# A change to a kernel

A Trainium2 kernel in raw Bass. Each change is traced through the code before it is run; then its result is given, and at the end why.

## The inputs

From the reference program:

~~~python
D_MODEL = 1024
BATCH = 1
SEQ = 256
DEPTH = 2
DEC_BATCH = 8
DEC_SEQ = 8
PAST_LEN = 256
PAGE_SIZE = 128
HEAD_DIM = 64
N_HEADS = (D_MODEL // 2) // HEAD_DIM
KV_HEADS = 2
IDX_HEADS = 8
IDX_DIM = 64
TOPK_MAX = 256
Q_BLOCK = 128
HG_KDIM = 128
HG_VDIM = 128
HG_HEADS = (D_MODEL // 2) // HG_VDIM
HG_CHUNK = 64
D_FF = 2816
P_DIM = 256
ROPE_THETA = 10000.0
EPS = 1e-6
ATT_WIDTH = N_HEADS * HEAD_DIM
HG_WIDTH = HG_HEADS * HG_VDIM
MIX_WIDTH = ATT_WIDTH + HG_WIDTH
SPLITS = (ATT_WIDTH, KV_HEADS * HEAD_DIM, KV_HEADS * HEAD_DIM,
          IDX_HEADS * IDX_DIM, IDX_DIM, IDX_HEADS,
          HG_HEADS * HG_KDIM, HG_HEADS * HG_KDIM, HG_WIDTH, HG_WIDTH)
IN_WIDTH = sum(SPLITS)
kernel_name = 'hymba_hgrn2_dsa_macaron_step'
_drawn_inputs = setup_inputs
def setup_inputs(seed: int = 0) -> dict:
    key = jax.random.key(seed)
    k = jax.random.split(key, 32)
    n_pages = PAST_LEN // PAGE_SIZE
    n_used = DEC_BATCH * n_pages
    n_pool = n_used + max(1, n_used // 4)
    page_table = jax.random.permutation(k[8], n_pool)[:n_used].reshape(DEC_BATCH, n_pages).astype(jnp.int32)
    d = D_MODEL
    return {
        'x_prompt': _normal(k[0], (BATCH, SEQ, d), 1.0),
        'x_sample': _normal(k[1], (DEC_BATCH, DEC_SEQ, d), 1.0),
        'p_prompt': _normal(k[2], (DEPTH, BATCH, SEQ, P_DIM), 1.0),
        'p_sample': _normal(k[3], (DEPTH, DEC_BATCH, DEC_SEQ, P_DIM), 1.0),
        'cache_k': _normal(k[4], (DEPTH, n_pool, PAGE_SIZE, KV_HEADS, HEAD_DIM), 1.0),
        'cache_v': _normal(k[5], (DEPTH, n_pool, PAGE_SIZE, KV_HEADS, HEAD_DIM), 1.0),
        'cache_idx_k': _normal(k[6], (DEPTH, n_pool, PAGE_SIZE, IDX_DIM), 1.0),
        'state_hgrn': _normal(k[7], (DEPTH, DEC_BATCH, HG_HEADS, HG_KDIM, HG_VDIM), 1.0),
        'page_table': page_table,
        'n_f1_pre': _gain(k[9], (DEPTH, d)),
        'n_f1_post': _gain(k[10], (DEPTH, d)),
        'w_f1_gate': _normal(k[11], (DEPTH, d, D_FF), d ** -0.5),
        'w_f1_up': _normal(k[12], (DEPTH, d, D_FF), d ** -0.5),
        'w_f1_down': _normal(k[13], (DEPTH, D_FF, d), D_FF ** -0.5),
        'n_mix_pre': _gain(k[14], (DEPTH, d)),
        'n_mix_post': _gain(k[15], (DEPTH, d)),
        'w_in': _normal(k[16], (DEPTH, d, IN_WIDTH), d ** -0.5),
        'hg_lb_logits': _normal(k[17], (DEPTH, HG_HEADS * HG_KDIM), 0.5),
        'hg_norm': _gain(k[18], (DEPTH, HG_VDIM)),
        'w_out': _normal(k[19], (DEPTH, MIX_WIDTH, d), MIX_WIDTH ** -0.5),
        'n_f2_pre': _gain(k[20], (DEPTH, d)),
        'n_f2_post': _gain(k[21], (DEPTH, d)),
        'w_f2_gate': _normal(k[22], (DEPTH, d, D_FF), d ** -0.5),
        'w_f2_up': _normal(k[23], (DEPTH, d, D_FF), d ** -0.5),
        'w_f2_down': _normal(k[24], (DEPTH, D_FF, d), D_FF ** -0.5),
        'n_ple_pre': _gain(k[25], (DEPTH, d)),
        'n_ple_post': _gain(k[26], (DEPTH, d)),
        'w_ple_proj': _normal(k[27], (DEPTH, P_DIM, d), P_DIM ** -0.5),
        'w_ple_gate': _normal(k[28], (DEPTH, d, d), d ** -0.5),
    }
def setup_inputs(seed=0):
    import zlib
    import numpy as np
    out = dict(_drawn_inputs(seed))
    spreads = {}
    factors = {'n_f2_pre': 3.059, 'n_f2_post': 3.668, 'n_ple_pre': 17.627, 'n_ple_post': 3.544}
    for name, (base, spread) in spreads.items():
        noise = np.random.default_rng([zlib.crc32(name.encode()), seed]).standard_normal(out[name].shape)
        drawn = base * np.exp(spread * noise) if base else spread * noise
        out[name] = jnp.asarray(drawn.astype(out[name].dtype))
    for name, factor in factors.items():
        out[name] = (out[name] * factor).astype(out[name].dtype)
    return out
~~~

## The kernel

This version passes the check below. Parts that the changes do not touch are left out, as marked.

~~~python
import numpy as np
import concourse.bass as bass
from concourse import mybir
from contextlib import ExitStack
F32 = mybir.dt.float32
F32R = mybir.dt.float32r
U8 = mybir.dt.uint8
I32 = mybir.dt.int32
ALU = mybir.AluOpType
ACT = mybir.ActivationFunctionType
AX = mybir.AxisListType
P = 128
LAYERS = 2
DM, KT = 1024, 8
TP, TS = 256, 64
T = TP + TS
SEQS, STEP = 8, 8
# ... lines 18 to 23 left out
HG = 4
# ... lines 25 to 74 left out
AUXD = _order(["r_tok", "rot_iq0", "rot_iq1", "rot_iq2", "rot_iq3", "iwT", "iwrow", "score_s",
# ... lines 76 to 98 left out
def constants():
# ... lines 100 to 145 left out
    own = np.zeros((TS, SEQS), f)
# ... lines 147 to 150 left out
EARLY = ["identity", "mean_model"]
def tables():
# ... lines 153 to 155 left out
    late = np.concatenate([np.pad(a, ((0, P - a.shape[0]), (0, 0))) for n, a in c.items() if n not in EARLY], 1)
# ... lines 157 to 165 left out
        self.sem = ctx.enter_context(nc.semaphore(name))
        self.name = name
        self.before, self.each, _ = totals.get(name, (0, 0, 0))
# ... lines 169 to 172 left out
class Counts:
    def __init__(self):
        self.in_layer, self.times = 0, 1
    def inc(self, sig, by=1):
        sig.seen[self.in_layer] += by * self.times
        return sig.sem, by
def build(nc, A, O, totals):
    ctx = ExitStack()
    counts = Counts()
    signals = {}
    def sig(name):
        signals[name] = Signal(nc, ctx, name, totals)
        return signals[name]
    def once(s):
        return counts.inc(s, 1)
    def dma(s):
        return counts.inc(s, 16)
    with ctx:
# ... lines 191 to 206 left out
        late = [n for n in consts if n not in EARLY and n != "level_masks"]
        early_table, late_table = (place(name, [P, sum(consts[n].shape[1] for n in names)])
# ... lines 209 to 240 left out
        iw_mask = place("iw_mask", [P, 4, TS])
        score0, score1 = place("score0", [P, 128]), place("score1", [P, 256])
        score_s = place("score_s", [TS, PADS + KEYS_S])
        assert cursor[0] - ffn_small >= 4 * 6 * T
        kv_tok = place("kv_tok", [P, 3, 256])
        ik_tok, iw_tok = place("ik_tok", [P, 3, 128]), place("iw_tok", [P, 3, NH])
        r_tok = place("r_tok", [P, 3])
        iwT = place("iwT", [NH, TS])
# ... lines 249 to 271 left out
        att_p, att_s = place("att_p", [P, 2, HG, P]), place("att_s", [TS, HG, TS])
        work_at = cursor[0]
        decay = [place(f"decay{i}", [P, HG, T]) for i in range(2)]
# ... lines 275 to 280 left out
        v_pages = place("v_pages", [P, 16, P])
# ... lines 282 to 294 left out
        s_mid = place("s_mid", [P, HG, P], at=cache_at + 4 * 7 * HG * P)
        key_tok = place("key_tok", [P, 3, HG, P], at=cache_at)
        v_own = place("v_own", [TS, 2, SEQS, P], at=cache_at + 4 * 3 * HG * P)
        probs_s = place("probs_s", [P, 4, KEYS_S], at=shared + 4 * HG * T)
# ... lines 299 to 304 stand in the diff
        caches_in, states_in, embeddings_in = sig("caches_in"), sig("states_in"), sig("embeddings_in")
        y_scaled = sig("y_scaled")
        slot_hi_ready, slot_lo_ready = sig("slot_hi_ready"), sig("slot_lo_ready")
        u_lo_ready = sig("u_lo_ready")
# ... lines 309 to 311 left out
        tile_done = sig("tile_done")
        pair_read = sig("pair_read")
        mix_read = sig("mix_read")
# ... lines 315 to 323 left out
        square_ready, square_added, ms_ready = sig("square_ready"), sig("square_added"), sig("ms_ready")
        inv_ready, r_post_ready = sig("inv_ready"), sig("r_post_ready")
        gate_scaled, gate_acted, hidden_ready = sig("gate_scaled"), sig("gate_acted"), sig("hidden_ready")
        ple_y_ready = sig("ple_y_ready")
        auxd_done, auxd_read = sig("auxd_done"), sig("auxd_read")
# ... lines 329 to 339 left out
        o_ready, inv_o_ready, r_o_ready = sig("o_ready"), sig("inv_o_ready"), sig("r_o_ready")
        state_decayed, states_done = sig("state_decayed"), sig("states_done")
        masked, exped, normed = sig("masked"), sig("exped"), sig("normed")
        attended = sig("attended")
        stored = sig("stored")
        y_stored = sig("y_stored")
        final_turned, final_copied = sig("final_turned"), sig("final_copied")
# ... lines 347 to 353 stand in the diff
        ADDS = KT - 2
        def sums_before(j):
            return max(1, j - 4)
        class Chain:
# ... lines 358 to 374 left out
        def _(sp):
            counts.in_layer = 0
            def load(L, n, parts, i=None):
                before = n - 2 if i is None else n
                if LOADS[before][0] in SPLIT_KINDS:
                    v = slot_lo_ready.at(L, splits_before(before) + 1 if before >= 0 else before + 1)
                    sp.wait_ge(slot_lo_ready.sem, v if i is None else v + (i * 2 - 2))
                else:
                    sp.wait_ge(tile_done.sem, tile_done.at(L, TILES_BEFORE[n - 1]))
                apart(sp)
                for dst, src in parts:
                    sp.dma_start(dst, src).then_inc(*dma(slot_in[n % 2]))
            def w(name, L):
                return A[name][bass.ds(L, 1)]
            def cols(name, L, at, n, kt=KT):
                return w(name, L)[:, :, at:at + n].rearrange("a (k p) n -> p (a k) n", p=P)
            def ffn(L, which):
# ... lines 392 to 401 left out
                counts.times = FT // 2 - 1
# ... lines 403 to 406 left out
                counts.times = KT // 2
# ... lines 408 to 414 left out
                counts.times = 1
            sp.dma_start(tokens[:, 0:2, :], A["x_prompt"].rearrange("a (t p) d -> p (a t) d", p=P)
                         ).then_inc(*dma(tokens_in))
            sp.dma_start(tokens[0:TS, 2, :], A["x_sample"].rearrange("b t d -> (b t) d")
                         ).then_inc(*dma(tokens_in))
            sp.dma_start(early_table[:, :], A["early"]).then_inc(*dma(early_in))
            sp.dma_start(rows_a[:, :], A["rows_a"]).then_inc(*dma(early_in))
            sp.dma_start(rows_b[:, :], A["rows_b"]).then_inc(*dma(early_in))
            counts.in_layer = 1
            with sp.Fori(0, LAYERS) as L:
# ... lines 425 to 443 left out
                sp.dma_start(p_tok[:, 0:2, :], w("p_prompt", L).rearrange("l a (t p) d -> p (l a t) d", p=P)
                             ).then_inc(*dma(embeddings_in))
                sp.dma_start(p_tok[0:TS, 2, :], w("p_sample", L).rearrange("l b t d -> (l b t) d")
                             ).then_inc(*dma(embeddings_in))
                for n in range(16):
                    sp.dma_start(k_pages[:, n, :], pool_k[bass.ds(pages[n], 1)].rearrange("a t d -> t (a d)")
                                 ).then_inc(*dma(caches_in))
                mix_load("kv", 0, [(slot_of("kv", 0, 256), cols("w_in", L, C_K, 256))])
                for n in range(16):
                    for twice in range(2):
                        sp.dma_start(i_pages[:, n, twice, :],
                                     pool_i[bass.ds(pages[n], 1)].rearrange("a t d -> t (a d)")
                                     ).then_inc(*dma(caches_in))
# ... lines 457 to 461 left out
                for n in range(16):
                    sp.dma_start(v_pages[:, n, :], pool_v[bass.ds(pages[n], 1)].rearrange("a t d -> t (a d)")
                                 ).then_inc(*dma(states_in))
                st = w("state_hgrn", L).rearrange("l b h d e -> d (l b) h e")
                for b in range(0, SEQS, 2):
                    sp.dma_start(state[:, b:b + 2], st[:, b:b + 2]).then_inc(*dma(states_in))
# ... lines 468 to 486 left out
            sp.dma_start(O["y_prompt"].rearrange("a (t p) d -> p (a t) d", p=P), yt[:, 0:2, :]
                         ).then_inc(*dma(y_stored))
            sp.dma_start(O["y_sample"].rearrange("b t d -> (b t) d"), yt[0:TS, 2, :]
                         ).then_inc(*dma(y_stored))
# ... lines 491 to 493 left out
        def _(pool):
            counts.in_layer = 0
            ch = Chain(pool, pool_steps)
            ch(pool.memset(kv_tok[:, :, :], 0.0))
            ch(pool.memset(ik_tok[:, :, :], 0.0))
            pool.wait_ge(constants_in.sem, 16 * N_CONST)
# ... lines 500 to 518 left out
            def hidden_rest(L, which):
                m = FT * (which - 1)
                counts.times = FT // 2
                with pool.Fori(0, FT // 2) as i:
                    for half in range(2):
                        pool.wait_ge(gate_acted.sem, gate_acted.at(L, m + half + 1) + i * 2)
                        apart(pool)
                        pool.wait_ge(pair_read.sem, pair_read.at(L, m + half + 1) + i * 2)
# ... lines 527 to 534 left out
                        pool.tensor_tensor(hidden_lo[:, at, :].rearrange("p a t -> p (a t)"),
                                           hidden_tmp[:, half, :],
                                           hidden_hi[:, at, :].bitcast(F32).rearrange("p a t -> p (a t)"),
                                           ALU.subtract).then_inc(*once(hidden_ready))
                counts.times = 1
                ch.n += 2 * (FT // 2 - 1)
            def squares_of_y(L, stage):
                pool.wait_ge(msx_ready.sem, msx_ready.at(L, stage + 1))
                apart(pool)
                add_squares(L, stage, square_ready, square_added, sumsq, ADDS)
# ... lines 545 to 558 left out
            def store(L, dst, src, rearrange):
                pool.dma_start(dst, src).then_inc(*dma(stored))
            counts.in_layer = 1
            with pool.Fori(0, LAYERS) as L:
                ch.enter(L)
# ... lines 564 to 569 stand in the diff
                apart(pool)
                rope_tokens(kv_tok[:, :, 0:128], None, 2)
                pool.wait_ge(mix_read.sem, mix_read.at(L, MIX_LAST["ikiw"]))
                apart(pool)
# ... lines 574 to 577 left out
                for name, src in (("k", kv_tok[:, :, 0:128]), ("v", kv_tok[:, :, 128:256]),
# ... lines 579 to 587 left out
                    pool.dma_start(d, src[:, 0:2]).then_inc(*dma(stored))
                    pool.dma_start(e, src[0:TS, 2]).then_inc(*dma(stored))
                pool.wait_ge(hg_dve.sem, hg_dve.at(L, HGD["scan"]))
                apart(pool)
                for n, h in enumerate(LEVELS):
# ... lines 593 to 595 left out
                    src, dst = level_view(hb, h), level_view(decay[n % 2], h)
# ... lines 597 to 603 left out
                for a, b in (((0, TP), CHUNK), ((TP, T), STEP)):
                    for hh in range(HG):
                        v = hb[:, hh, a[0]:a[1]].rearrange("p (c s) -> p c s", s=b)
                        d = decay[1][:, hh, a[0]:a[1]].rearrange("p (c s) -> p c s", s=b)
                        ins = pool.tensor_tensor(d, v[:, :, b - 1:b].to_broadcast(list(v.shape)), v, ALU.subtract)
                ins.then_inc(*once(diff_ready))
                pool.wait_ge(mix_read.sem, mix_read.at(L, MIX_LAST["hi"]))
                apart(pool)
                def own_values(h):
                    vv = v_tok[0:TS, 2, h * P:(h + 1) * P].rearrange("p (a e) -> p a e", a=1)
                    oo = own_seq[:, :].rearrange("p (b a) -> p b a", a=1)
                    pool.tensor_tensor(v_own[:, h % 2], vv.to_broadcast([TS, SEQS, P]),
                                       oo.to_broadcast([TS, SEQS, P]), ALU.mult).then_inc(*once(v_own_ready))
# ... lines 617 to 620 left out
                for h in range(HG):
                    pool.wait_ge(auxa_done.sem, auxa_done.at(L, AUXA[f"o{h}"] + 1))
                    apart(pool)
                    last = decay[0][:, h, TP + STEP - 1::STEP].rearrange("p (b a) -> p b a", a=1)
                    pool.tensor_tensor(state[:, :, h, :], state[:, :, h, :], last.to_broadcast([P, SEQS, P]),
                                       ALU.mult).then_inc(*once(state_decayed))
                for h in (2, 3):
                    pool.wait_ge(auxd_done.sem, auxd_done.at(L, AUXD[f"state_s{h - 2}b"] + 1))
# ... lines 629 to 632 left out
                pool.dma_start(O["hgrn_prompt"][bass.ds(L, 1)].rearrange("l a h d e -> d (l a h) e"),
                               s_end[:, :, :]).then_inc(*dma(stored))
                pool.wait_ge(states_done.sem, states_done.at(L, 2))
                apart(pool)
                pool.dma_start(O["hgrn_sample"][bass.ds(L, 1)].rearrange("l b h d e -> d (l b h) e"),
                               state[:, :, :, :].rearrange("p b h e -> p (b h) e")).then_inc(*dma(stored))
# ... lines 639 to 647 left out
            counts.in_layer = 2
        @block.scalar
        def _(act):
            counts.in_layer = 0
            ch = Chain(act, act_steps)
# ... lines 653 to 662 stand in the diff
                for j in range(KT):
                    act.wait_ge(x_ready.sem, x_ready.at(L, stage * KT + j + 1 - KT))
                    apart(act)
# ... lines 666 to 674 left out
            def split_hi(L, n, i=None):
                size = split_size(n)
                full = slot_in[n % 2]
# ... lines 678 to 685 left out
            def tiles_out(L, kind, stage):
                per = dict(down1=1, out=2, down2=1)[kind]
                for j in range(KT):
                    act.wait_ge(tile_done.sem, tile_done.at(L, tile_at(kind, j // per, j % per) + 1))
# ... lines 690 to 697 left out
                    act.activation(sq[:, j % 4, :], ps[:, 4 + j % 2, 0:T], ACT.Square
                                   ).then_inc(*once(square_ready))
# ... lines 700 to 705 left out
            def ple_square(L, j):
                act.wait_ge(pair_read.sem, pair_read.at(L, 2 * FT + j + 1))
# ... lines 708 to 710 left out
                act.activation(sq[:, j % 4, :], y[:, j, :], ACT.Square).then_inc(*once(square_ready))
# ... lines 712 to 720 left out
            def ffn(L, which):
# ... lines 722 to 724 left out
                def split_next(n, i=None):
                    v = tile_done.at(L, t0 + n + 1)
                    act.wait_ge(tile_done.sem, v if i is None else v + i * 2)
# ... lines 728 to 755 left out
            with act.Fori(0, LAYERS) as L:
# ... lines 757 to 776 left out
                act.wait_ge(mix_read.sem, mix_read.at(L, MIX_LAST["hf"]))
# ... lines 778 to 780 left out
                act.wait_ge(mix_read.sem, mix_read.at(L, MIX_LAST["hq"]))
# ... lines 782 to 804 left out
                act.activation(decay[0][:, :, :], hb[:, :, :], ACT.Ln).then_inc(*once(hg_exp))
                act.wait_ge(auxd_done.sem, auxd_done.at(L, AUXD["score_s"] + 1))
                apart(act)
                for n, h in enumerate(LEVELS):
                    act.wait_ge(diff_ready.sem, diff_ready.at(L, n + 1))
                    c = T if 2 * h <= STEP else TP
                    act.activation(decay[n % 2][:, :, 0:c], decay[n % 2][:, :, 0:c], ACT.Exp
# ... lines 812 to 814 left out
                act.activation(decay[0][:, :, :], hb[:, :, :], ACT.Exp).then_inc(*once(decay_ready))
                act.wait_ge(diff_ready.sem, diff_ready.at(L, n + 1))
                act.activation(decay[1][:, :, :], decay[1][:, :, :], ACT.Exp).then_inc(*once(decay_ready))
# ... lines 818 to 828 left out
                act.wait_ge(inv_o_ready.sem, inv_o_ready.at(L, 1))
                act.activation(decay[1][:, 0, :], decay[1][:, 0, :], ACT.Sqrt).then_inc(*once(r_o_ready))
# ... lines 831 to 846 left out
                act.wait_ge(mix_read.sem, mix_read.at(L, MIX_LAST["hgate"]))
                act.activation(hgate[:, :, :], hgate[:, :, :], ACT.Silu).then_inc(*once(hg_exp))
                for k in range(3):
                    m = TOK_TILES[k][1]
                    auxa(L, f"pTs{k}", probsT_s[0:m, k, :, :],
# ... lines 852 to 870 left out
                ple_square(L, KT - 1)
                root(L, 4, inv_ready, inv_post[:, :], r_post[:, :], r_post_ready)
            counts.in_layer = 2
        @block.vector
# ... lines 875 to 880 stand in the diff
            dve.wait_ge(turned.sem, KT + 1)
            dve.tensor_copy(gains[:, :, :, :].rearrange("p a l k -> p (a l k)"), ps[:, 0, 320:448]
                            ).then_inc(*once(turned_read))
# ... lines 884 to 895 left out
            ch(dve.reciprocal(bounds_tmp[:, 4, :], bounds_tmp[:, 3, :]))
            for a in (1, 2):
                ch(dve.tensor_tensor(bounds_tmp[:, a, :], bounds_tmp[:, a, :], bounds_tmp[:, 4, :], ALU.mult))
# ... lines 899 to 905 stand in the diff
                dve.sem_inc(*once(s))
            dve.sem_inc(*counts.inc(x_ready, KT))
            dve.wait_ge(constants_in.sem, 16 * N_CONST)
            ch(dve.tensor_copy(level_masks[:, :, :], masks_in[:, :, :]))
            dve.sem_inc(*once(setup_done))
            def norm_in(L, stage):
                dve.wait_ge(msx_ready.sem, msx_ready.at(L, stage + 1))
                ch(dve.tensor_scalar(inv_pre[:, :], ps[:, 7, 0:T], EPS, None, ALU.add))
                dve.reciprocal(inv_pre[:, :], inv_pre[:, :]).then_inc(*once(invx_ready))
            def split_lo(L, n, i=None):
# ... lines 916 to 919 left out
                dve.tensor_tensor(slot_lo[n % 2][:, 0:size], slots[n % 2][:, 0:size],
                                  slot_hi[n % 2][:, 0:size].bitcast(F32), ALU.subtract
                                  ).then_inc(*once(slot_lo_ready))
# ... lines 923 to 928 left out
            def norm_out(L, stage, norm, u_norm=None):
                dve.wait_ge(ms_ready.sem, ms_ready.at(L, stage + 1))
                ch(dve.tensor_scalar(inv_post[:, :], ps[:, 6, 0:T], EPS, None, ALU.add))
                dve.reciprocal(inv_post[:, :], inv_post[:, :]).then_inc(*once(inv_ready))
# ... lines 933 to 951 left out
            def ffn(L, which):
# ... lines 953 to 958 left out
                def step(n, i=None, split=True):
                    h = n % 2
                    dve.wait_ge(tile_done.sem, at(tile_done, t0 + n + 1, i))
                    apart(dve)
                    dve.wait_ge(hidden_ready.sem, at(hidden_ready, m + n - 1, i))
# ... lines 964 to 966 left out
                    dve.tensor_tensor(up_out[:, h, :], ps[:, 2 * h + 1, 0:T], r_pre[:, :], ALU.mult
                                      ).then_inc(*once(pair_read))
                    if split:
                        split_lo(L, n0 + n + 2, i)
                    dve.wait_ge(pair_read.sem, at(pair_read, m + n + 1, i))
# ... lines 972 to 985 left out
                counts.times = FT // 2 - 2
# ... lines 987 to 989 left out
                counts.times = 1
# ... lines 991 to 996 left out
            def mix_tile(L, kind, i, k):
                n = tile_at(kind, i, k)
                dve.wait_ge(tile_done.sem, tile_done.at(L, n + 1))
                apart(dve)
                return ps[:, (n - tile_at("iq", 0)) % 2, :]
            def auxd(L, name):
                k = AUXD[name]
# ... lines 1004 to 1009 left out
            def own(s, L, n):
                dve.wait_ge(s.sem, s.at(L, n))
                apart(dve)
            def rope_feature(L, raw, dst, dst_s, j, name):
# ... lines 1014 to 1019 left out
                dve.tensor_tensor(dst_s[:, :, j, :], a, b, ALU.add).then_inc(*once(auxd_read))
                own(auxd_read, L, AUXD[name] + 1)
# ... lines 1022 to 1027 left out
            counts.in_layer = 1
            with dve.Fori(0, LAYERS) as L:
                ch.enter(L)
                own(x_ready, L, 0)
# ... lines 1032 to 1036 left out
                                  ).then_inc(*once(gain_ready))
                split_lo(L, 0)
                for j in range(KT):
                    rest_of_u(L, 0, 0, j)
# ... lines 1041 to 1046 stand in the diff
                apart(dve)
                def feature_tile(kind, i, k, dst):
                    bank = mix_tile(L, kind, i, k)
                    dve.tensor_tensor(dst[:, 2 * i + k, :], bank[:, 0:T], r_pre[:, :], ALU.mult
                                      ).then_inc(*once(mix_read))
# ... lines 1052 to 1057 left out
                dve.tensor_copy(r_tok[0:TS, 2:3], bank[0:TS, 2:3]).then_inc(*once(auxd_read))
                own(auxd_read, L, AUXD["r_tok"] + 1)
                feature_tile("iq", 1, 0, raw_iq)
                feature_tile("iq", 1, 1, raw_iq)
                for t, (_, m) in enumerate(TOK_TILES):
                    bank = mix_tile(L, "kv", 0, t)
                    dve.tensor_scalar(kv_tok[0:m, t, :], bank[0:m, 0:256], r_tok[0:m, t:t + 1], None, ALU.mult
                                      ).then_inc(*once(mix_read))
                    rope_feature(L, raw_iq, iq, iq_s, t, f"rot_iq{t}")
                rope_feature(L, raw_iq, iq, iq_s, 3, "rot_iq3")
                for t, (_, m) in enumerate(TOK_TILES):
# ... lines 1069 to 1071 left out
                    dve.tensor_scalar(ik_tok[0:m, t, 0:64], bank[0:m, 0:64], r_tok[0:m, t:t + 1], None, ALU.mult
                                      ).then_inc(*once(mix_read))
# ... lines 1074 to 1077 left out
                dve.tensor_copy(iwT[:, :], bank[0:NH, 0:TS]).then_inc(*once(auxd_read))
                bank = auxd(L, "iwrow")
                dve.tensor_tensor(iw_mask[:, :, :],
                                  bank[:, 0:TS].rearrange("p (a t) -> p a t", a=1).to_broadcast([P, 4, TS]),
                                  own_token[:, :, :], ALU.mult).then_inc(*once(auxd_read))
# ... lines 1083 to 1094 left out
                for t in (1, 0):
                    score, fill, keys = fills[t]
                    order = [0, 1, 4, 5, 2, 3, 6, 7] if t else range(NH)
                    for m, h in enumerate(order):
# ... lines 1099 to 1106 left out
                        if m == NH - 1:
                            mark(f"score{t}", ins)
                            own(scored, L, EV[f"score{t}"])
# ... lines 1110 to 1113 left out
                ch.add(dve.tensor_copy(score_s[:, PADS:PADS + PAST], bank[0:TS, 0:PAST]))
                dve.tensor_tensor(score_s[:, PADS + PAST:], bank[0:TS, PAST:KEYS_S], causal_s[:, :], ALU.add
                                  ).then_inc(*once(auxd_read))
# ... lines 1117 to 1134 left out
                for n in range(6):
# ... lines 1136 to 1138 left out
                    dve.tensor_scalar(v_tok[0:m, t, 256 * i:256 * i + 256], bank[0:m, 0:256],
                                      r_tok[0:m, t:t + 1], None, ALU.mult).then_inc(*once(mix_read))
# ... lines 1141 to 1161 left out
                dve.tensor_tensor(att_s[:, :, :], b[0:TS, 0:HG * TS].rearrange("p (h t) -> p h t", h=HG),
                                  identity[0:TS, 0:TS].rearrange("p (a t) -> p a t", a=1).to_broadcast([TS, HG, TS]),
                                  ALU.mult).then_inc(*once(big_read_dve))
                n += 1
                def products(lv):
# ... lines 1167 to 1172 left out
                    e, s = level_view(decay[lv % 2], h), level_view(scaled[lv % 2], h)
# ... lines 1174 to 1176 left out
                def keep(lv):
                    own(big_read_dve, L, BIGD_BEFORE(LEVEL_BIG[lv][0]))
                    for c, k in enumerate(LEVEL_BIG[lv]):
# ... lines 1180 to 1184 left out
                        else:
                            m = level_masks[0:TS, lv, 0:TS].rearrange("p (a t) -> p a t", a=1)
                            dve.copy_predicated(att_s[:, :, :], m.to_broadcast([TS, HG, TS]),
                                                b[0:TS, 0:HG * TS].rearrange("p (h t) -> p h t", h=HG)
# ... lines 1189 to 1194 left out
                own(big_read_dve, L, BIGD_BEFORE(BIG["att"]))
# ... lines 1196 to 1198 left out
                ch(dve.tensor_tensor(hq[:, :, :], hq[:, :, :], decay[0][:, :, :], ALU.mult))
                dve.wait_ge(decay_ready.sem, decay_ready.at(L, nl + 2))
                apart(dve)
                dve.tensor_tensor(scaled[0][:, :, :], hk[:, :, :], decay[1][:, :, :], ALU.mult
                                  ).then_inc(*once(att_ready))
                own(att_ready, L, 1)
                feature_tile("hgate", 0, 0, hgate)
                bank = auxd(L, "state0")
                dve.tensor_copy(s_mid[:, :, :].rearrange("p h e -> p (h e)"), bank).then_inc(*once(auxd_read))
                own(auxd_read, L, AUXD["state0"] + 1)
                bank = auxd(L, "state1")
                for h in range(HG):
                    ins = dve.scalar_tensor_tensor(out=s_end[:, h, :], in0=s_mid[:, h, :],
                                                   scalar=decay[0][:, h, TP - 1:TP],
                                                   in1=bank[:, h * P:(h + 1) * P], op0=ALU.mult, op1=ALU.add)
                ins.then_inc(*once(auxd_read))
                own(auxd_read, L, AUXD["state1"] + 1)
                dve.sem_inc(*once(states_done))
                feature_tile("hgate", 0, 1, hgate)
                top_rounds(score_s[:, :], ROUNDS_S - 2, TS)
                top_mask(score_s[:, :])
                dve.tensor_tensor(score_s[:, PADS + PAST:], score_s[:, PADS + PAST:], causal_s[:, :], ALU.add
                                  ).then_inc(*once(att_ready))
                own(att_ready, L, 2)
                feature_tile("hgate", 1, 0, hgate)
# ... lines 1224 to 1231 stand in the diff
                    for half in range(2):
                        bank = auxd(L, f"state_s{h}{'ab'[half]}")
# ... lines 1234 to 1239 stand in the diff
                    bank = auxd(L, f"r_o{h}")
                    dve.scalar_tensor_tensor(out=o_hg[:, h, :], in0=o_hg[:, h, :], scalar=bound[:, 2, 0:1],
                                             in1=bank[:, 0:T], op0=ALU.mult, op1=ALU.mult
                                             ).then_inc(*once(auxd_read))
                def mask_scores(t):
# ... lines 1245 to 1256 left out
                    own(big_read_dve, L, BIGD_BEFORE(b0 + len(order)))
                    dve.tensor_scalar(peak[:, t, :], peak[:, t, :], -(HD ** -0.5), None, ALU.mult
                                      ).then_inc(*once(masked))
                    own(masked, L, 2 - t)
                def normalise(t):
# ... lines 1262 to 1264 left out
                    ch(dve.reciprocal(total[:, t, :], total[:, t, :]))
# ... lines 1266 to 1269 left out
                def keep_attended(name, t0, m):
                    bank = auxd(L, name)
                    dve.tensor_copy(mixed[:, 0:4, t0:t0 + m], bank.rearrange("p (j t) -> p j t", j=4)
                                    ).then_inc(*once(auxd_read))
# ... lines 1274 to 1277 left out
                own(big_read_dve, L, BIGD_BEFORE(BIG["att_s"] + 4))
# ... lines 1279 to 1290 left out
                ch(dve.reciprocal(total[:, 2, 0:4], total[:, 2, 0:4]))
# ... lines 1292 to 1295 left out
                own(auxd_read, L, AUXD["r_o3"] + 1)
# ... lines 1297 to 1306 left out
                ins.then_inc(*once(auxd_read))
                own(auxd_read, L, AUXD["pvs"] + 1)
                dve.sem_inc(*once(attended))
# ... lines 1310 to 1323 left out
                for j in range(KT):
                    b = 2 * (j % 2)
                    dve.wait_ge(tile_done.sem, tile_done.at(L, tile_at("ple", j // 2, j % 2) + 1))
# ... lines 1327 to 1329 left out
                    dve.tensor_tensor(y[:, j, :], ps[:, b + 1, 0:T], gate_out[:, j % 2, :], ALU.mult
                                      ).then_inc(*once(pair_read))
# ... lines 1332 to 1334 left out
            counts.in_layer = 2
# ... lines 1336 to 1342 left out
        def _(pe):
            counts.in_layer = 0
# ... lines 1345 to 1349 left out
                ins.then_inc(*once(turned))
            pe.wait_ge(turned_read.sem, 1)
            pe.transpose(ps[:, 0, 320:448], rows_a[:, :], identity[:, :]).then_inc(*once(turned))
            pe.wait_ge(turned_read.sem, 2)
# ... lines 1354 to 1360 stand in the diff
            def slot_full(L, n, i=None):
                full = slot_in[n % 2]
                value = full.at(L, dma_count_before(n) + 16 * DMAS(n))
                if i is not None:
# ... lines 1365 to 1372 left out
            def mean_y(L, stage):
                wait(square_added, square_added.at(L, (stage + 1) * ADDS))
                pe.matmul(ps[:, 6, 0:T], mean_model[:, :], sumsq[:, :], start=True, stop=False)
                wait(square_ready, square_ready.at(L, (stage + 1) * KT))
# ... lines 1377 to 1394 left out
            def ffn(L, which, stage):
# ... lines 1396 to 1398 left out
                def tile(half, i=None):
                    v = slot_lo_ready.at(L, splits_before(n0) + half + 1)
                    pe.wait_ge(slot_lo_ready.sem, v if i is None else v + i * 2)
# ... lines 1402 to 1404 left out
                    v = pair_read.at(L, m + half - 1)
                    pe.wait_ge(pair_read.sem, v if i is None else v + i * 2)
                    parts = (ps[:, 2 * half, 0:T], lambda k: hi[:, 0, k, :], lambda k: lo[:, 0, k, :], *u_parts)
                    up = (ps[:, 2 * half + 1, 0:T], lambda k: hi[:, 1, k, :], lambda k: lo[:, 1, k, :], *u_parts)
                    if half == 0 and i is None:
                        for k in range(KT):
                            wait(u_lo_ready, u_lo_ready.at(L, stage // 2 * KT + k + 1))
                            product_split(*parts, first=k, end=k + 1)
                            product_split(*up, once(tile_done) if k == KT - 1 else None, first=k, end=k + 1)
# ... lines 1414 to 1420 left out
                    product_split(*up, once(tile_done))
# ... lines 1422 to 1424 left out
                counts.times = FT // 2 - 1
# ... lines 1426 to 1428 left out
                counts.times = 1
                n0 = LOAD_AT[f"down{which}", 0]
                wait(hidden_ready, hidden_ready.at(L, m + FT - 2))
                y0 = (0 if which == 1 else 2) * KT
                counts.times = KT // 2
                with pe.Fori(0, KT // 2) as i:
                    for half in range(2):
                        pe.wait_ge(slot_lo_ready.sem,
                                   slot_lo_ready.at(L, splits_before(n0) + half + 1) + i * 2)
# ... lines 1438 to 1440 left out
                        pe.wait_ge(square_ready.sem, square_ready.at(L, y0 + half - 1) + i * 2)
# ... lines 1442 to 1445 left out
                        if half == 0:
                            wait(hidden_ready, hidden_ready.at(L, m + FT))
                        product_split(*parts, once(tile_done), first=FT - 2)
                counts.times = 1
                mean_y(L, 0 if which == 1 else 2)
            def mix_bank(L, n):
                wait(mix_read, mix_read.at(L, n - 1))
                return ps[:, n % 2, :]
            base = tile_at("iq", 0)
            def feature_tile(L, kind, i, k):
# ... lines 1456 to 1460 left out
                product(bank[:, 0:T], lambda c: s[:, c, 128 * k:128 * k + 128], us(), once(tile_done))
            def token_tiles(L, kind, i, width, after=None):
# ... lines 1463 to 1465 left out
                for t, (a, m) in enumerate(TOK_TILES):
                    bank = mix_bank(L, tile_at(kind, i, t) - base)
                    product(bank[0:m, 0:width], lambda c: u[:, c, a:a + m],
                            [s[:, c, :] for c in range(KT)], once(tile_done))
                    if after is not None:
                        after(t)
            def rotation(L, what, raw, j):
                bank = auxd(L, f"rot_{what}{j}")
                if j == 0:
                    wait(mix_read, mix_read.at(L, tile_at(what, 1, 1) - base + 1))
                pe.matmul(bank[:, 0:T], rotate[:, :], raw[:, j, :], start=True, stop=True
                          ).then_inc(*once(auxd_done))
            def aux(L, table, name, done, read):
                k = table[name]
                wait(read, read.at(L, k - 1))
                return ps[:, ((2, 7) if table is AUXD else (3, 6))[k % 2], :]
            def auxd(L, name):
                return aux(L, AUXD, name, auxd_done, auxd_read)
# ... lines 1484 to 1487 left out
            def sample_scores(bank, queries, new, past, b, start):
                for g in range(2):
# ... lines 1490 to 1492 left out
                    pe.matmul(out[:, 0:PAST], lhs,
                              past[rows, 2 * b:2 * b + 2, :].rearrange("p n t -> p (n t)"),
                              start=start, stop=True, skip_group_check=True)
                    ins = pe.matmul(out[:, PAST:KEYS_S], lhs, new[rows, TP:T], start=start, stop=True,
                                    skip_group_check=True)
                return ins
# ... lines 1499 to 1504 stand in the diff
                s = slots[LOAD_AT["iq", 0] % 2][:, 0:KT * 256].rearrange("p (k n) -> p k n", k=KT)
                for c in range(KT):
                    wait(u_ready, u_ready.at(L, KT + c + 1))
                    for k in range(2):
                        ins = pe.matmul(banks[k][:, 0:T], s[:, c, 128 * k:128 * k + 128], u[:, c, :],
                                        start=(c == 0), stop=(c == KT - 1))
                        if c == KT - 1:
                            ins.then_inc(*once(tile_done))
# ... lines 1513 to 1542 left out
                for name, src in (("kT", kv_tok), ("ikT", ik_tok)):
# ... lines 1544 to 1548 left out
                pe.transpose(bank[0:NH, 0:TS], iw_tok[0:TS, 2, :], identity[0:TS, 0:TS]
                             ).then_inc(*once(auxd_done))
                wait(auxd_read, auxd_read.at(L, AUXD["iwT"] + 1))
                bank = auxd(L, "iwrow")
                pe.matmul(bank[:, 0:TS], head_row[:, :], iwT[:, :], start=True, stop=True
# ... lines 1554 to 1579 left out
                wait(auxd_read, auxd_read.at(L, AUXD["iwrow"] + 1))
# ... lines 1581 to 1627 left out
                wait(auxd_read, auxd_read.at(L, AUXD["state0"] + 1))
                for h in range(HG):
# ... lines 1630 to 1634 left out
                    pe.matmul(bank[:, TP:T], v(2, TS), att_s[:, h, :], start=True, stop=True,
                              skip_group_check=True)
# ... lines 1637 to 1649 left out
                for h in range(HG):
                    wait(v_own_ready, v_own_ready.at(L, h + 1))
                    for half in range(2):
                        bank = auxd(L, f"state_s{h}{'ab'[half]}")
                        pe.matmul(bank, key_tok[0:TS, 2, h, :],
# ... lines 1655 to 1657 left out
                for h in range(HG):
                    bank = auxd(L, f"r_o{h}")
                    pe.matmul(bank[:, 0:T], mean_head[32 * h:32 * h + 1, :], decay[1][32 * h:32 * h + 1, 0, :],
# ... lines 1661 to 1681 left out
                def weigh(t, keys):
                    bank = auxd(L, f"pv{t}")
                    for k in range(keys):
                        wait(auxa_read, auxa_read.at(L, AUXA[f"pT{t}_{k}1"] + 1))
                        for g in range(2):
                            ins = pe.matmul(bank[64 * g:64 * g + 64, :], kv_tok[:, k, 128 + 64 * g:192 + 64 * g],
# ... lines 1688 to 1692 left out
                for pair in range(4):
# ... lines 1694 to 1697 left out
                    pe.matmul(bank[:, 0:KEYS_S], spread[:, pair, :], score_s[:, PADS:], start=True, stop=True,
                              skip_group_check=True)
# ... lines 1700 to 1712 left out
                for k, (a, m) in enumerate(TOK_TILES):
                    bank = auxa(L, f"pTs{k}")
                    for pair in range(4):
                        ins = pe.transpose(bank[0:m, pair * P:(pair + 1) * P], probs_s[:, pair, a:a + m],
                                           identity[:, :])
# ... lines 1718 to 1731 stand in the diff
                    slot_full(L, LOAD_AT["out", i])
                    apart(pe)
                    s = slots[LOAD_AT["out", i] % 2][:, 0:KT * 256].rearrange("p (k n) -> p k n", k=KT)
                    for k in range(2):
                        pe.wait_ge(square_ready.sem, square_ready.at(L, KT + 2 * i + k - 1))
                        apart(pe)
                        product(ps[:, 4 + k, 0:T], lambda c: s[:, c, 128 * k:128 * k + 128],
                                [mixed[:, c, :] for c in range(KT)], once(tile_done))
# ... lines 1740 to 1742 left out
                for i in range(4):
                    n = LOAD_AT["ple", i]
                    wait(slot_lo_ready, slot_lo_ready.at(L, splits_before(n) + 1))
# ... lines 1746 to 1753 left out
                    def embedding(k):
                        c128 = slice(128 * k, 128 * k + 128)
                        wait(pair_read, pair_read.at(L, 2 * FT + 2 * i + k - 1))
                        product_split(ps[:, 2 * k + 1, 0:T], lambda c: hi[:, KT + c, c128],
                                      lambda c: lo[:, KT + c, c128], *p_parts)
                    if i == 0:
                        embedding(0)
                        embedding(1)
                        for c in range(KT):
                            wait(u_lo_ready, u_lo_ready.at(L, 2 * KT + c + 1))
                            for k in range(2):
                                gate(k, first=c, end=c + 1, last=once(tile_done) if c == KT - 1 else None)
                        mean_x(L, 3)
                        continue
                    for k in range(2):
                        embedding(k)
                        gate(k, last=once(tile_done))
                mean_y(L, 3)
            counts.in_layer = 2
# ... lines 1773 to 1791 left out
def declared(nc, arrays):
    A = {name: nc.dram_tensor(f"in_{name}", a.shape, mybir.dt.from_np(a.dtype), kind="ExternalInput").ap()
         for name, a in arrays.items()}
    O = {name: nc.dram_tensor(f"out_{name}", shape, F32, kind="ExternalOutput").ap() for name, shape in _OUTS}
    return A, O
# ... lines 1797 to 1806 left out
~~~

## The check

Each version is built for the chip and then run in the instruction-level simulator with its race detector on. The run must end, and the outputs must be finite and agree with the reference within bounds. A version can fail by a data race, a semaphore race, a deadlock, NaN or inf, wrong values, a read of memory that it has not written, or a refusal by the build. The simulator fills memory that was never written with NaN and refuses most reads of bytes that still belong to an earlier tile.

## Change 1, to the kernel above

~~~diff
--- before.py
+++ after.py
@@ -299,6 +299,7 @@
         probsT_s = place("probsT_s", [P, 3, 4, P], at=cache_at)
         o_hg = place("o_hg", [P, HG, T], at=shared)
         ps = ctx.enter_context(nc.psum_tensor("ps", [P, 8, 512], F32))
+        late_in = sig("late_in")
         constants_in, early_in = sig("constants_in"), sig("early_in")
         tokens_in = sig("tokens_in")
         slot_in = [sig("slot0_in"), sig("slot1_in")]
@@ -347,7 +348,7 @@
         passed = sig("passed")
         dve_steps, act_steps, pool_steps = sig("dve_steps"), sig("act_steps"), sig("pool_steps")
         block = ctx.enter_context(nc.Block())
-        N_CONST = 2
+        N_CONST = 1
         def apart(eng):
             eng.sem_inc(passed.sem, 1)
         Y_BY_DVE = 3
@@ -564,6 +565,7 @@
                 squares_of_x(L, 0)
                 hidden_rest(L, 1)
                 squares_of_y(L, 0)
+                pool.wait_ge(late_in.sem, 16)
                 scale_y(L, 0)
                 squares_of_x(L, 1)
                 pool.wait_ge(mix_read.sem, mix_read.at(L, MIX_LAST["kv"]))
@@ -653,10 +655,11 @@
             act.wait_ge(tokens_in.sem, 32)
             act.dma_start(masks_in[:, :, :], A["level_masks"].rearrange("p (a b) -> p a b", a=len(LEVELS))
                           ).then_inc(*dma(constants_in))
-            act.dma_start(late_table[:, :], A["late"]).then_inc(*dma(constants_in))
             act.wait_ge(bounds_exp.sem, 1)
             act.activation(bounds_tmp[:, 1, :], bounds_tmp[:, 1, :], ACT.Exp)
             act.activation(bounds_tmp[:, 2, :], bounds_tmp[:, 2, :], ACT.Exp).then_inc(*once(bounds_exp))
+            act.wait_ge(slot_in[0].sem, 32)
+            act.dma_start(late_table[:, :], A["late"]).then_inc(*dma(late_in))
             act.wait_ge(constants_in.sem, 16 * N_CONST)
             def make_u(L, stage, norm):
                 dst = u if stage == 1 else u_hi
@@ -875,6 +878,8 @@
         def _(dve):
             counts.in_layer = 0
             ch = Chain(dve, dve_steps)
+            for s in (tile_done, slot_lo_ready):
+                dve.sem_inc(*counts.inc(s, 2))
             for k in range(KT):
                 dve.wait_ge(turned.sem, k + 1)
                 dve.tensor_copy(x[:, k, :], ps[:, k, 0:T]).then_inc(*once(turned_read))
@@ -899,7 +904,7 @@
             ch(dve.tensor_tensor(bounds_tmp[:, 3, :], bounds_tmp[:, 1, :], bounds_tmp[:, 2, :], ALU.add))
             ch(dve.tensor_tensor(bounds[:, 0, :], bounds_tmp[:, 1, :], bounds_tmp[:, 1, :], ALU.subtract))
             ch(dve.tensor_tensor(bounds[:, 1, :], bounds_tmp[:, 3, :], bounds_tmp[:, 1, :], ALU.subtract))
-            for s in (pair_read, mix_read, square_ready, hidden_ready, tile_done, slot_lo_ready,
+            for s in (pair_read, mix_read, square_ready, hidden_ready,
                       auxd_read, auxa_read):
                 dve.sem_inc(*counts.inc(s, 2))
             for s in (msx_ready, ms_ready):
@@ -1041,6 +1046,7 @@
                 split_lo(L, 1)
                 norm_in(L, 0)
                 ffn(L, 1)
+                dve.wait_ge(late_in.sem, 16)
                 norm_out(L, 0, 1)
                 norm_in(L, 1)
                 dve.wait_ge(r_pre_ready.sem, r_pre_ready.at(L, 2))
@@ -1224,8 +1230,6 @@
                 bank = auxd(L, "ms_o")
                 dve.tensor_scalar(decay[1][:, 0, :], bank[:, 0:T], EPS, float(P) ** -2, ALU.add, ALU.mult
                                   ).then_inc(*once(auxd_read))
-                own(auxd_read, L, AUXD["ms_o"] + 1)
-                dve.reciprocal(decay[1][:, 0, :], decay[1][:, 0, :]).then_inc(*once(inv_o_ready))
                 for h in range(HG):
                     dve.wait_ge(state_decayed.sem, state_decayed.at(L, h + 1))
                     apart(dve)
@@ -1234,6 +1238,8 @@
                         v = state[:, 4 * half:4 * half + 4, h, :]
                         dve.tensor_tensor(v, v, bank.rearrange("p (b e) -> p b e", b=4), ALU.add
                                           ).then_inc(*once(auxd_read))
+                    if h == 2:
+                        dve.reciprocal(decay[1][:, 0, :], decay[1][:, 0, :]).then_inc(*once(inv_o_ready))
                 own(auxd_read, L, AUXD["state_s3b"] + 1)
                 dve.sem_inc(*once(states_done))
                 for h in range(HG):
@@ -1354,7 +1360,6 @@
             pe.transpose(ps[:, 1, 320:330], rows_b[:, :], identity[0:10, 0:10]).then_inc(*once(turned))
             pe.wait_ge(turned_read.sem, KT + 2)
             pe.wait_ge(setup_done.sem, 1)
-            pe.wait_ge(constants_in.sem, 16 * N_CONST)
             def wait(s, value):
                 pe.wait_ge(s.sem, value)
                 apart(pe)
@@ -1499,6 +1504,7 @@
             counts.in_layer = 1
             with pe.Fori(0, LAYERS) as L:
                 ffn(L, 1, 0)
+                pe.wait_ge(late_in.sem, 16)
                 slot_full(L, LOAD_AT["iq", 0])
                 apart(pe)
                 banks = [mix_bank(L, k) for k in range(2)]
@@ -1718,14 +1724,14 @@
                     ins.then_inc(*once(auxa_done))
                 wait(auxa_read, auxa_read.at(L, AUXA["pTs2"] + 1))
                 bank = auxd(L, "pvs")
+                pe.matmul(bank, kv_tok[0:TS, 2, 128:256], probsT_s[0:TS, 2, :, :].rearrange("p n t -> p (n t)"),
+                          start=True, stop=True, skip_group_check=True)
                 for b in range(SEQS):
                     out = bank[:, 64 * b:64 * b + 64]
                     c = slice(64 * (b % 2), 64 * (b % 2) + 64)
                     for k in range(2):
-                        pe.matmul(out, v_pages[:, 2 * b + k, :], probsT_s[:, k, b // 2, c],
-                                  start=(k == 0), stop=False)
-                    ins = pe.matmul(out, kv_tok[0:TS, 2, 128:256], probsT_s[0:TS, 2, b // 2, c],
-                                    start=False, stop=True)
+                        ins = pe.matmul(out, v_pages[:, 2 * b + k, :], probsT_s[:, k, b // 2, c],
+                                        start=False, stop=True, skip_group_check=True)
                 ins.then_inc(*once(auxd_done))
                 wait(attended, attended.at(L, 2))
                 for i in range(4):
~~~

### Trace

1. The diff, in order.
- A new signal `late_in`, and `N_CONST` goes 2 to 1.
- Pool: `late_in` wait before `scale_y(L, 0)`.
- ACT: the `late_table` DMA moves after the bounds `Exp` pair and after `act.wait_ge(slot_in[0].sem, 32)`, and increments `late_in`.
- DVE: seeds of 2 on `tile_done` and `slot_lo_ready` move to the head of the setup.
- DVE: `late_in` wait before `norm_out(L, 0, 1)`.
- DVE: `reciprocal(decay[1][:, 0, :])` moves into the state loop at h == 2, and `own(auxd_read, L, AUXD["ms_o"] + 1)` goes.
- PE: the `constants_in` wait goes, and a `late_in` wait follows `ffn(L, 1, 0)`.
- PE: in `pvs`, one 512-column starting matmul replaces eight 64-column own-token matmuls.

2. Counts. `constants_in` now gets one DMA (masks), 16, and its ACT, Pool and DVE waits ask 16 * 1 = 16. `late_in` gets one DMA, 16, before the loop, and all three loop waits ask 16. The semaphore is never cleared, so trip L=1 passes at once. Each wait equals the whole total, so no partial completion meets it.

3. Can ACT hang on `slot_in[0] >= 32`? SP issues the token and early DMAs, then load 0. Its `before` is -2, so Python takes `LOADS[-2]`. If that kind is split, the wait is `slot_lo_ready.at(L, -1)` = 2 + 0 - 1 = 1, and load 1 asks `at(L, 0)` = 2. Both are met by the seed of 2. If it were not split, the wait would be on `tile_done`, also seeded at the head. DVE performs both before its first `turned` wait, so neither needs ACT. Load 0 brings a gate and an up matrix (`hi[:, 0]`, `hi[:, 1]`) from two DRAM tensors, hence two DMAs and 32; the exact list is in left-out lines. No cycle appears.

4. Could other increments satisfy 32? Slot 0's next load is n=2, which waits for the low split of load 0. That split subtracts `slot_hi`, which ACT writes in `split_hi`, later in ACT's order than this wait. So load 2 cannot be issued before ACT has passed, and the 32 comes only from load 0. The Trainium skill's DMA page says that only the full increment means all data landed and warns about two DMAs sharing a semaphore; here the wait is for the full sum of both.

5. Do the early seeds upset ordering? PE increments `tile_done` only after `setup_done`, which DVE raises after its seeds; `slot_lo_ready` is DVE's own. Totals are unchanged. The physical effect is that slots 0 and 1 can be filled while tokens are still being transposed. Would that overwrite `tokens`, `rows_a` or `bounds_tmp`? The placements are left out. For `masks_in` the old seeds already preceded its copy, so the loads could already overlap it. No printed line shows a slot alias; this stays a residual risk. Load 2 onward still needs a DVE split that comes after the setup.

6. Readers of `late_table`. `EARLY` holds `identity` and `mean_model`, and these serve the setup transposes, `mean_x` and `mean_y`. PE meets `rotate`, `head_row`, `spread` and `mean_head` after `ffn(L, 1, 0)`, behind the new wait. PE's removed `constants_in` wait covered the masks too, but only DVE reads `masks_in`, and DVE waits 16. DVE's `own_token` and `causal_s` uses come after `norm_out(L, 0, 1)`. Pool's `rope_tokens` and `own_seq` uses come after `scale_y(L, 0)`. Pool's lines 500 to 518 are left out; no printed early statement on Pool reads the table. ACT has no wait, but its printed reads are PSUM, `hb`, `decay` and other working data. The closure is by printed readers.

7. Do the new waits deadlock? The late DMA depends on load 0 and the bounds exchange, both independent of anything after `ffn(L, 1, 0)` on PE, DVE or Pool. ACT issues it before entering its own loop. The waits sit directly before other waits without `apart`; PE's setup already had back-to-back `turned_read`, `setup_done` and `constants_in` waits, showing that the form is accepted.

8. Reciprocal after its producer. The DVE `tensor_scalar` writes `decay[1][:, 0, :]` and increments `auxd_read`; the explicit own-wait is gone. The Trainium skill's Vector page says a same-engine read-after-write is not made safe by DRAIN, so another order is needed. By h == 2 DVE has passed `auxd(L, "state_s0b")` and later banks. PE's `aux` waits `read.at(L, k - 1)` before writing bank k. With `ms_o` at index m and the seed of 2, its read brings the count to at(L, m + 1). State halves follow at m+1, m+2, ...; index m+2 waits at(L, m + 1), hence after the `ms_o` write. DVE then waits for that bank's `auxd_done`. At h=0 this is already ordered, at h=2 (m+5, m+6) more strongly, and h=3 needs nothing more. The producer is complete before the reciprocal.

9. Later `inv_o_ready`: ACT waits for 1, takes the square root and raises `r_o_ready`; PE uses it at `r_o0`, after all four state heads. To reach h=2, DVE needs `state_decayed` 1 to 3 (Pool, after `auxa_done` o0 to o2), and banks through `state_s2b`. PE needs `v_own_ready` 3, which Pool produces after `state_s0b` is done. None of these printed conditions depends on ACT's square root. Meanwhile the state additions touch `state`, and Pool's decay multiply reads `decay[0]`, so `decay[1]` is undisturbed. No cycle or WAR follows.

10. `pvs` shapes: lhsT `kv_tok[0:64, 2, 128:256]` gives K=64, M=128; rhs `probsT_s[0:64, 2, :, :]` is 4 * 128 = 512 fp32 columns; output 128 x 512 fixes one 2 KiB bank exactly. Old column block b read n = b//2 and offset 64 * (b % 2), flat position 128 * (b//2) + 64 * (b % 2) = 64b. For b=0 it is 0, b=3 gives 192, b=7 gives 448, all equal to the output column. `pTs2` with m=64 fills all four pairs of those rows, and PE waits for its read at +1.

11. Accumulation bits. The Trainium skill's PSUM page says `first_mm` clears the bank over its quadrants and sets the written columns; here all 512 columns and 128 partitions. Sixteen later matmuls with `start=False` therefore add, two per block. `stop=True` on the first has no effect on the bits, and `skip_group_check=True` is on every new instruction. PE matmuls complete in order, and only the last raises `auxd_done`, so DVE reads a finished sum. Formerly each block started its own group; now nothing clears bits in between. The sum is the same three terms in another order.

12. Weighing. The riskiest new access is the reciprocal of `decay[1][:, 0, :]` without its own-wait, closed by `wait(read, read.at(L, k - 1))` through `auxd(L, "state_s0b")`. The `pvs` rewrite is closed by the full-bank start. What remains is unseen placement around the early slot loads and unseen readers of the late table. The forecast is a pass.

Verdict before the run: it passes the check (chance of passing: 82 in 100).

### Result

The version passed the check.

## Why change 1 passed

A near version deadlocked:

~~~text
DeadlockException: Deadlock detected!
simulate(): machine quiescent with 12 timeline(s) still parked — deadlock:
  Core 0: ACT waits for SP, SP waits for DVE, DVE waits for ACT.
  The program has branches, so an instruction said to be still to come may never run.
  Core 0: ACT is stuck at I-1909 (DMACopy, kernel.py:659): slot0_in (Sem104) is 0 and must be >= 32. SP I-161 (DMACopy, kernel.py:387) would add 16, but comes 2 instructions after I-156, where SP is stuck; 32 more instructions would add to it.
[cut]
~~~

From that version to this one:

~~~diff
--- before.py
+++ after.py
@@ -656,9 +656,9 @@
             act.dma_start(masks_in[:, :, :], A["level_masks"].rearrange("p (a b) -> p a b", a=len(LEVELS))
                           ).then_inc(*dma(constants_in))
-            act.wait_ge(slot_in[0].sem, 32)
-            act.dma_start(late_table[:, :], A["late"]).then_inc(*dma(late_in))
             act.wait_ge(bounds_exp.sem, 1)
             act.activation(bounds_tmp[:, 1, :], bounds_tmp[:, 1, :], ACT.Exp)
             act.activation(bounds_tmp[:, 2, :], bounds_tmp[:, 2, :], ACT.Exp).then_inc(*once(bounds_exp))
+            act.wait_ge(slot_in[0].sem, 32)
+            act.dma_start(late_table[:, :], A["late"]).then_inc(*dma(late_in))
             act.wait_ge(constants_in.sem, 16 * N_CONST)
             def make_u(L, stage, norm):
@@ -879,4 +879,6 @@
             counts.in_layer = 0
             ch = Chain(dve, dve_steps)
+            for s in (tile_done, slot_lo_ready):
+                dve.sem_inc(*counts.inc(s, 2))
             for k in range(KT):
                 dve.wait_ge(turned.sem, k + 1)
@@ -903,5 +905,5 @@
             ch(dve.tensor_tensor(bounds[:, 0, :], bounds_tmp[:, 1, :], bounds_tmp[:, 1, :], ALU.subtract))
             ch(dve.tensor_tensor(bounds[:, 1, :], bounds_tmp[:, 3, :], bounds_tmp[:, 1, :], ALU.subtract))
-            for s in (pair_read, mix_read, square_ready, hidden_ready, tile_done, slot_lo_ready,
+            for s in (pair_read, mix_read, square_ready, hidden_ready,
                       auxd_read, auxa_read):
                 dve.sem_inc(*counts.inc(s, 2))
~~~

The new ACT wait is the place most likely to break: `act.wait_ge(slot_in[0].sem, 32)` needs load 0. SP issues load 0 only after a DVE-seeded semaphore allows it: `slot_lo_ready` for a split kind, otherwise `tile_done`.

In the near version that wait stood before the bounds `Exp` pair, and the seeds of 2 stood after the bounds arithmetic. DVE needed ACT's `bounds_exp`, SP needed DVE's seed, and ACT needed SP's load. The message reports this ring: `slot0_in` is 0 and must be >= 32, SP is stuck at I-156, and I-161, which would add 16, comes behind it. SP's semaphore is likely `slot_lo_ready`; the message does not name it. DVE's wait is likely on `bounds_exp`.

The passing version cuts the ring twice. `for s in (tile_done, slot_lo_ready):` now runs before DVE's first `turned` wait. ACT also raises `bounds_exp` before it waits for the slot. By the printed order either cut alone opens this ring (not run). The deciding rule comes from the code: a wait must not precede an increment that its own supplier needs.

In `pvs`, one starting matmul covers all 512 columns, and the sixteen `start=False` matmuls add to them. The moved reciprocal is ordered by `wait(read, read.at(L, k - 1))`, since DVE has passed `auxd` for `state_s0b` by then.

The trace in hindsight. The forecast was right. Step 3 decided it: it computes thresholds 1 and 2 against the early seed of 2 and finds "No cycle appears". Step 7 adds the bounds exchange, although step 12 ranks the reciprocal as riskier than this ring. The recount holds: `state_s0b` at m+2 waits for at(L, m + 1), h == 2 uses m+5 and m+6, and 8 * 2 = 16 matmuls follow the full start.

Steps 3, 5, 6 and 8 rested partly on left-out lines: load 0's two DMAs, slot placement, unseen table readers and the order of `AUXD`. The pass settles for the simulator that 32 is reachable and that no race or wrong value arises there. It does not settle the chip.

To carry over. When a DMA is delayed behind another queue's load, trace which seed lets that load issue, and check that neither the seed nor its engine ahead of the seed waits for something that the delayed engine has yet to signal.
